# A change to a kernel

A Trainium2 kernel in Tile. Each change is traced through the code before it is run; then its result is given, and at the end why.

## The inputs

From the reference program:

~~~python
D_MODEL = 1024
BATCH = 1
SEQ = 1024
DEPTH = 1
HEAD_DIM = 64
NSA_HEADS = 8
NSA_KV = 2
NSA_GROUP = NSA_HEADS // NSA_KV
CMP_LEN = 32
CMP_STRIDE = 16
CMP_HIDDEN = 256
SEL_BLOCK = 64
SEL_TOPN = 8
SEL_Q_BLOCK = 64
NSA_WINDOW = 512
SWA_HEADS = 8
SWA_KV = 2
SWA_GROUP = SWA_HEADS // SWA_KV
SWA_WINDOW = 128
Q_BLOCK = 128
ROPE_THETA = 10000.0
LN_EPS = 1e-5
NEG_INF = -1e30
FORCE_SCORE = 1e9
NSA_WIDTH = NSA_HEADS * HEAD_DIM
SWA_WIDTH = SWA_HEADS * HEAD_DIM
NSA_KV_WIDTH = NSA_KV * HEAD_DIM
SWA_KV_WIDTH = SWA_KV * HEAD_DIM
DEEPNORM_ALPHA = (2 * DEPTH) ** 0.25
DEEPNORM_BETA = (8 * DEPTH) ** -0.25
IN_SPLITS = [NSA_WIDTH,
             2 * NSA_KV_WIDTH,
             2 * NSA_KV_WIDTH,
             2 * NSA_KV_WIDTH,
             3 * NSA_HEADS,
             NSA_WIDTH,
             SWA_WIDTH,
             2 * SWA_KV_WIDTH,
             SWA_WIDTH,
             2 * D_MODEL]
IN_WIDTH = sum(IN_SPLITS)
_drawn_inputs = setup_inputs
def setup_inputs(seed: int = 0) -> dict:
    key = jax.random.key(seed)
    ks = jax.random.split(key, 20)
    nrm = lambda k, shape, s: jax.random.normal(k, shape, jnp.float32) * s
    L = DEPTH
    x = jax.random.normal(ks[0], (BATCH, SEQ, D_MODEL), jnp.float32)
    c = jax.random.normal(ks[1], (BATCH, D_MODEL), jnp.float32)
    positions = (jnp.arange(SEQ, dtype=jnp.int32)[None, :]
                 + jax.random.randint(ks[2], (BATCH, 1), 0, 1024, dtype=jnp.int32))
    return {
        'x': x,
        'c': c,
        'positions': positions,
        'w_ada': nrm(ks[3], (L, D_MODEL, 3 * D_MODEL), 0.5 * D_MODEL ** -0.5),
        'b_ada': nrm(ks[4], (L, 3 * D_MODEL), 0.01),
        'w_in': nrm(ks[5], (L, D_MODEL, IN_WIDTH), D_MODEL ** -0.5),
        'cmp_pos_k': nrm(ks[6], (L, CMP_LEN, HEAD_DIM), 0.02),
        'cmp_w1_k': nrm(ks[7], (L, CMP_LEN * HEAD_DIM, CMP_HIDDEN), (CMP_LEN * HEAD_DIM) ** -0.5),
        'cmp_w2_k': nrm(ks[8], (L, CMP_HIDDEN, HEAD_DIM), CMP_HIDDEN ** -0.5),
        'cmp_pos_v': nrm(ks[9], (L, CMP_LEN, HEAD_DIM), 0.02),
        'cmp_w1_v': nrm(ks[10], (L, CMP_LEN * HEAD_DIM, CMP_HIDDEN), (CMP_LEN * HEAD_DIM) ** -0.5),
        'cmp_w2_v': nrm(ks[11], (L, CMP_HIDDEN, HEAD_DIM), CMP_HIDDEN ** -0.5),
        'sinks': nrm(ks[12], (L, SWA_HEADS), 0.5),
        'w_up_a': nrm(ks[13], (L, NSA_WIDTH, D_MODEL), DEEPNORM_BETA * NSA_WIDTH ** -0.5),
        'w_up_b': nrm(ks[14], (L, SWA_WIDTH, D_MODEL), DEEPNORM_BETA * SWA_WIDTH ** -0.5),
        'w_out': nrm(ks[15], (L, D_MODEL, D_MODEL), DEEPNORM_BETA * D_MODEL ** -0.5),
        'ln_g': 1.0 + nrm(ks[16], (L, D_MODEL), 0.01),
        'ln_b': nrm(ks[17], (L, D_MODEL), 0.01),
    }
def setup_inputs(seed=0):
    import zlib
    import numpy as np
    out = dict(_drawn_inputs(seed))
    spreads = {}
    factors = {'c': 3.258,
     'w_ada': 3.476,
     'b_ada': 8.0,
     'w_in': 3.229,
     'cmp_pos_k': 8.0,
     'cmp_w1_k': 8.0,
     'cmp_w2_k': 8.0,
     'cmp_pos_v': 49.325,
     'cmp_w1_v': 8.0,
     'cmp_w2_v': 8.0,
     'sinks': 200.0,
     'w_up_a': 4.79,
     'w_up_b': 4.254,
     'w_out': 3.147,
     'ln_g': 197.415,
     'ln_b': 192.958}
    for name, (base, spread) in spreads.items():
        noise = np.random.default_rng([zlib.crc32(name.encode()), seed]).standard_normal(out[name].shape)
        drawn = base * np.exp(spread * noise) if base else spread * noise
        out[name] = __import__('jax').numpy.asarray(drawn.astype(out[name].dtype))
    for name, factor in factors.items():
        out[name] = (out[name] * factor).astype(out[name].dtype)
    return out
~~~

## The kernel

This version passes the check below. Parts that the changes do not touch are left out, as marked.

~~~python
import math
from contextlib import ExitStack
import concourse.bass as bass
import concourse.tile as tile
from concourse import mybir
F32 = mybir.dt.float32
F32R = mybir.dt.float32r
BF = mybir.dt.bfloat16
F16 = mybir.dt.float16
I32 = mybir.dt.int32
AF = mybir.ActivationFunctionType
OP = mybir.AluOpType
AX = mybir.AxisListType
PSUM = bass.MemoryType.PSUM
DRAM = bass.MemoryType.DRAM
D = 1024
S = 1024
NT = 8
KT = 8
IN_W = 5144
OFF_QA, OFF_KV, OFF_ZA, OFF_QB, OFF_KVB, OFF_ZB, OFF_GM = 0, 512, 1304, 1816, 2328, 2584, 3096
NEG = -1e30
# ... lines 23 to 28 stand in the diff
WARM = 0
AHEAD = 4
PARTS = 4
TRB = (2, 3, 4, 5)
MS, PJ = (2, 3, 4), (6, 7)
ANCH, ANCHB = 9, 2
WARM2 = 1
ADA0 = 3
W0AT = 7
PEJ = 1
U0 = 6
CAT = 1
TPOOL, TCUT = 0, (256, 256)
MROW = 1
KEEP = 4
GPAD = 56
CW = 20
M0 = 0
TAB = 2
UACT = (2, 3, 4, 5, 6, 7)
# ... lines 49 to 52 left out
EU = 1
# ... lines 54 to 59 left out
ORD = {"a": (UP, UP), "b": (UP, UP)}
# ... lines 61 to 81 left out
        self.L, self.ids, self.n = L, ids, 0
    def tile(self, shape=(128, 512), dt=F32, **kw):
        self.n += 1
        return self.L.bank(self.ids[(self.n - 1) % len(self.ids)], shape, dt)
class Layer:
# ... lines 87 to 98 left out
    def pool(self, name, bufs=1, space=None, side=None):
        kw = dict(name=name, bufs=bufs, reuse_waits="tile")
        if space is not None:
            kw["space"] = space
        if side is not None:
            kw["side"] = side
        cm = self.tc.tile_pool(**kw)
        p = cm.__enter__()
        return p, cm
    def close(self, cm):
        cm.__exit__(None, None, None)
    def identities(self):
# ... lines 111 to 113 left out
        self.mhalf, self.onec, self.poff = (self.c.tile([128, 1], F32, name=n) for n in ("mhalf", "onec", "poff"))
# ... lines 115 to 120 left out
        nc.gpsimd.memset(self.poff, POFF)
    def consts(self):
# ... lines 123 to 127 left out
        self.mk = c.tile([128, 640], F32, name="mk")
        nc.gpsimd.memset(self.mk, 0.0)
        nc.gpsimd.affine_select(self.mk[:, 0:128], self.mk[:, 128:256], pattern=[[1, 128]], compare_op=OP.is_gt,
                                fill=NEG, base=0, channel_multiplier=-1)
        nc.gpsimd.affine_select(self.mk[:, 512:640], self.mk[:, 128:256], pattern=[[-1, 128]], compare_op=OP.is_ge,
                                fill=NEG, base=0, channel_multiplier=1)
        self.mkt = c.tile([128, 2, 128], F32, name="mkt")
        nc.gpsimd.affine_select(self.mkt[:, 0], self.mk[:, 128:256], pattern=[[1, 128]], compare_op=OP.is_ge,
                                fill=NEG, base=0, channel_multiplier=-1)
        nc.gpsimd.affine_select(self.mkt[:, 1], self.mk[:, 128:256], pattern=[[-1, 128]], compare_op=OP.is_gt,
                                fill=NEG, base=0, channel_multiplier=1)
        self.vis = c.tile([128, NT, 64], F32, name="vis")
        nc.gpsimd.memset(self.vis, 0.0)
        nc.gpsimd.affine_select(self.vis, self.vis, pattern=[[128, NT], [-16, 64]], compare_op=OP.is_ge, fill=NEG,
                                base=-31, channel_multiplier=1)
        nc.gpsimd.memset(self.vis[:, :, 63:64], NEG)
        self.forced = c.tile([128, NT, 16], F32, name="forced")
        nc.gpsimd.memset(self.forced, 1e9)
        for hf in range(2):
            f = self.forced[64 * hf:64 * hf + 64]
            nc.gpsimd.affine_select(f, f, pattern=[[-2, NT], [1, 16]], compare_op=OP.is_ge, fill=0.0, base=1 - hf,
                                    channel_multiplier=0)
            nc.gpsimd.affine_select(f, f, pattern=[[2, NT], [-1, 16]], compare_op=OP.is_ge, fill=NEG, base=hf,
# ... lines 151 to 166 left out
    def tables(self):
# ... lines 168 to 174 left out
        nc.vector.tensor_tensor(ang, pos[:, :, None].to_broadcast([128, 8, 32]),
                                fr[:, None, :].to_broadcast([128, 8, 32]), op=OP.mult)
        n = scr[:, 1]
        magic = 12582912.0
        nc.vector.tensor_scalar(n, ang, 1.0 / TWO_PI, magic, op0=OP.mult, op1=OP.add)
# ... lines 180 to 182 left out
        nc.vector.scalar_tensor_tensor(r, nf, -C1_2PI, af, op0=OP.mult, op1=OP.add)
        nc.vector.scalar_tensor_tensor(r, nf, -C2_2PI, r, op0=OP.mult, op1=OP.add)
        nc.vector.scalar_tensor_tensor(r, nf, -C3_2PI, r, op0=OP.mult, op1=OP.add)
# ... lines 186 to 188 left out
        nc.vector.scalar_tensor_tensor(ab, r, -1.0, r, op0=OP.mult, op1=OP.max)
        self.cos = c.tile([128, 8, 32], F32, name="cos")
        self.sin = c.tile([128, 8, 32], F32, name="sin")
        self.nsin = c.tile([128, 8, 32], F32, name="nsin")
        hp = su.tile([128, 1], F32, name="half_pi")
        nc.gpsimd.memset(hp, math.pi / 2)
        nc.scalar.activation(self.sin.rearrange("p a b -> p (a b)"), r, AF.Sin)
        nc.scalar.activation(self.cos.rearrange("p a b -> p (a b)"), ab, AF.Sin, bias=hp, scale=-1.0)
        nc.vector.tensor_scalar(self.nsin, self.sin, -1.0, None, op0=OP.mult)
        self.dump("cos", self.cos)
        self.dump("sin", self.sin)
# ... lines 200 to 221 left out
    def proj(self, ps, t, w, ks=range(KT), first=0, last=KT - 1):
# ... lines 223 to 228 left out
    def rope(self, dst, src, t, tp, eng, cos=None, sin=None):
        n = src.shape[1] // 64
        cos = self.cos if cos is None else cos
        sin = (self.nsin, self.sin) if sin is None else sin
        bufs = RB if tp is self.pe else 1
        a = tp.tile([128, 2 * n, 32], F32, name="rope_a", tag="rope_a", bufs=bufs)
        b = tp.tile([128, n, 2, 32], F32, name="rope_b", tag="rope_b", bufs=bufs)
        s4 = src.rearrange("p (h f j) -> p h f j", f=2, j=32)
        eng.tensor_tensor(a, src.rearrange("p (x j) -> p x j", j=32),
                          cos[:, t, None, :].to_broadcast([128, 2 * n, 32]), op=OP.mult)
        for f in range(2):
            eng.tensor_tensor(b[:, :, f, :], s4[:, :, 1 - f, :], sin[f][:, t, None, :].to_broadcast([128, n, 32]),
                              op=OP.mult)
        return self.nc.gpsimd.tensor_tensor(dst, a.rearrange("p x j -> p (x j)"),
                                            b.rearrange("p h f j -> p (h f j)"), op=OP.add).ins
# ... lines 244 to 264 left out
    def v_split(self, br, ps, tp):
# ... lines 266 to 268 left out
        nc.tensor.transpose(ps[:, :128], m[:, 0:1].to_broadcast([128, 128]), self.idf)
# ... lines 270 to 274 left out
        nc.vector.tensor_scalar(m[:, 3:4], m[:, 3:4], 2.0 ** 14, None, op0=OP.mult)
        inv = self.vinv[br]
        nc.vector.tensor_scalar(inv, m[:, 2:3], 2.0 ** -14, None, op0=OP.mult)
        for g in range(2):
            v = self.V[br][g]
            r = self.vr[br][:, :, g * 64:g * 64 + 64]
            nc.scalar.activation(v[:, :, 0:64], r, AF.Copy, scale=m[:, 3:4])
            nc.vector.scalar_tensor_tensor(v[:, :, 65:129], r, m[:, 3:4], v[:, :, 0:64], op0=OP.mult, op1=OP.subtract)
    def start(self):
# ... lines 284 to 295 left out
        for t in range(NT):
# ... lines 297 to 302 left out
            xt.append(su.tile([128, D], F32, name="x", tag="x", bufs=XB))
# ... lines 304 to 311 left out
        if ADA1 >= NT:
# ... lines 313 to 315 left out
        ps, wps = self.bank(7), self.bank(6)
# ... lines 317 to 322 left out
        nc.vector.tensor_tensor(csg, csg, crow, op=OP.mult)
# ... lines 324 to 337 left out
        def modulate(j):
# ... lines 339 to 352 left out
            else:
                run = ps[:, 0:256].rearrange("p (i c) -> p i c", i=2)
                ac = su.tile([128, 2, 128], F32, name="modacc", tag="modacc", bufs=2)
                nc.vector.tensor_scalar(run, wt[j][:, 0], self.ccol[:, 0:1], None, op0=OP.mult)
                for k in range(1, KT):
                    nc.vector.scalar_tensor_tensor(ac if k == KT - 1 else run, wt[j][:, k], self.ccol[:, k:k + 1],
                                                   run, op0=OP.mult, op1=OP.add)
# ... lines 360 to 362 left out
            if j in UACT:
                for i in range(2):
                    nc.scalar.activation(mc[:, i:i + 1], md[:, i:i + 1], AF.Identity,
                                         bias=bcol[:, 8 * i + j:8 * i + j + 1])
# ... lines 367 to 369 left out
        def make_u(j, mc, parts=1, which=None):
            n = S // parts
            for i in range(parts) if which is None else which:
                tok = slice(i * n, i * n + n)
                l = lnT[:, j, tok]
                if j in UACT:
                    nc.scalar.activation(l, l, AF.Identity, bias=mc[:, 0:1], scale=mc[:, 1:2])
                else:
                    nc.vector.tensor_scalar(l, l, mc[:, 1:2], mc[:, 0:1], op0=OP.mult, op1=OP.add)
# ... lines 379 to 382 left out
        for t in range(NT):
            warm(WARM2)
            x_ = xt[t]
            while len(ln) < min(NT, t + AHEAD):
                ln.append(self.ln_start(xt[len(ln)], len(ln) in ACT_STATS, su))
            nm, rstd, nb = ln[t]
            if t not in DVE_NORM:
                nc.scalar.activation(x_, x_, AF.Identity, bias=nb, scale=rstd)
            else:
                norm = nc.vector.tensor_scalar(x_, x_, nm, rstd, op0=OP.add, op1=OP.mult).ins
# ... lines 393 to 431 left out
        for j in range(KT):
            if j + 2 < KT:
                ready(j + 2)
            for t in range(NT - 1):
                first(j, t)
        for j in range(KT):
            first(j, NT - 1)
        self.acc1 = acc
    def ln_start(self, x, act, p):
        nc = self.nc
        v = p.tile([128, 8], F32, name="lnv", tag="lnv", bufs=8)
        nm, ss, rstd, nb = (v[:, i:i + 1] for i in range(4))
        if act:
            jk = p.tile([128, D], BF, name="lnjk", tag="scr")
            nc.scalar.activation(jk, x, AF.Identity, scale=-1.0 / D, accum_out=nm)
            nc.scalar.activation(jk, x, AF.Square, bias=nm, accum_out=ss)
            nc.gpsimd.tensor_scalar(ss, ss, 1.0 / D, None, op0=OP.mult)
            self.rstd(rstd, ss)
        else:
            st = p.tile([128, 2, 6], F32, name="lnst", tag="lnst", bufs=3)
            for i in range(2):
                nc.vector.bn_stats(st[:, i, :], x[:, i * 512:(i + 1) * 512])
            with self.tc.high_priority(HP):
                nc.vector.bn_aggr(v[:, 6:8], st)
            self.rstd(rstd, v[:, 7:8])
            nc.gpsimd.tensor_scalar(nm, v[:, 6:7], -1.0, None, op0=OP.mult)
        nc.gpsimd.tensor_tensor(nb, nm, rstd, op=OP.mult)
        return nm, rstd, nb
# ... lines 460 to 462 left out
    def evac_c1(self, t, pss, tp, trp):
        nc = self.nc
        raws = []
        for i, ps in enumerate(pss):
            kr = tp.tile([128, 128], F32, name="kr", tag="kr", bufs=4)
            vraw = tp.tile([128, 128], F32, name="vraw", tag="vraw", bufs=4)
            add = self.rope(kr, ps[:, 0:128], t + i, tp, nc.vector)
# ... lines 470 to 472 left out
            raws.append((kr, vraw))
# ... lines 474 to 494 left out
    def kv_tail(self, t, rows, br, tp, trp, eng):
        kr = tp.tile([128, 128], F32, name="kr2", tag="kr", bufs=4 if tp is self.pe else 2)
        self.rope(kr, rows, t, tp, eng)
# ... lines 498 to 502 left out
    def new_kv(self, ps, br, vp):
        self.K[br] = [p.tile([128, 2, 1024], F32R, name=f"K{br}{g}") for g, p in enumerate(ps)]
        if len(self.K) == 2:
            for x in self.K:
                self.V[x] = [p.tile([128, 1088], F16, name=f"V{x}{g}") for g, p in enumerate(ps)]
                self.V[x] = [v[:, :NT * VW].rearrange("p (t c) -> p t c", c=VW) for v in self.V[x]]
        self.new_v(br, vp)
    def new_v(self, br, vp):
        self.vinv[br] = self.c2.tile([128, 1], F32, name="vinv" + br)
        self.vr[br] = vp.tile([128, NT, 128], F32, name="vr" + br, tag="vr" + br)
        self.vm[br] = vp.tile([128, NT], F32, name="vm" + br)
    def fixed_kv(self, br, es=None):
        nc = self.nc
        for g in range(2):
            nc.gpsimd.memset(self.V[br][g][:, :, 64:65], 1.0)
            dst = self.K[br][g][64:128, 1, :]
            if br == "w":
                nc.gpsimd.tensor_copy(dst.rearrange("p (a b) -> p a b", a=8),
                                      self.ew[64:128, None, :].to_broadcast([64, 8, 128]))
            else:
                nc.gpsimd.tensor_copy(dst, es[64:128, :])
    def compress(self, cp, hp):
# ... lines 525 to 529 left out
        for v, nm in enumerate("kv"):
            prow = cp.tile([16, 128], F32, name="prow", tag="prow")
# ... lines 532 to 536 left out
            w2 = cp.tile([128, 2, 128], F32, name="w2", tag="w2")
# ... lines 538 to 550 left out
            rows = cp.tile([128, 512], F32, name="hrow", tag="hrow")
# ... lines 552 to 557 left out
            hs = cp.tile([128, 2, 127], F32, name="hs", tag="hs")
            hb = cp.tile([128, 2], F32, name="hbias", tag="hbias", bufs=2)
            nc.vector.tensor_tensor(hs, turned[:, 0:2, 1:128], h2[:, :, 0:127], op=OP.add)
            nc.vector.tensor_tensor(hb, turned[:, 0:2, 0], h2[:, :, 127], op=OP.add)
            if v == 0:
                h = cp.tile([128, 2, 126], F32, name="hidk", tag="hid")
            else:
                h = cp.tile([128, 2, 2, 128], F32, name="hidv", tag="hid")
                nc.gpsimd.memset(h, 0.0)
            for f in range(2):
                sg = cp.tile([128, 128], F32, name="hsg", tag="hsg", bufs=2)
                nc.scalar.activation(sg[:, :127], hs[:, f], AF.Sigmoid, bias=hb[:, f:f + 1])
                src = rawap(hs, f * 127, [[64, 2], [1, 63]])
                sgc = sg.rearrange("p (g c) -> p g c", g=2)[:, :, 0:63]
                if v == 0:
                    nc.vector.scalar_tensor_tensor(h[:, f, :].rearrange("p (g c) -> p g c", g=2), src, hb[:, f:f + 1],
                                                   sgc, op0=OP.add, op1=OP.mult)
                else:
                    for r in range(2):
                        nc.vector.scalar_tensor_tensor(h[:, f, :, r * 64:r * 64 + 63], src, hb[:, f:f + 1], sgc,
                                                       op0=OP.add, op1=OP.mult)
            yield 0
            if v == 0:
# ... lines 581 to 583 left out
                kc = cp.tile([128, 2, 64], F32, name="kc")
# ... lines 585 to 598 left out
def mix(a, b, share=1.0):
    ta = tb = 0.0
    for x in a:
        ta += x or 0
        while b is not None and tb < ta * share:
            try:
                tb += next(b) or 0.02
            except StopIteration:
                b = None
    if b is not None:
        for _ in b:
            pass
class Att:
    def __init__(self, L, q, work):
        self.L, self.q, self.w = L, q, work
        self.ms, self.st, self.av = Banks(L, MS), Banks(L, ST), Banks(L, (5,))
        nc = L.nc
        self.nc = nc
        self.U = {}
        self.qbt = []
        for i in range(2):
            q = work.tile([128, 4, 128], F32R, name=f"qbt{i}")
# ... lines 621 to 626 stand in the diff
    def rows_off(self, i):
        if not self.off[i]:
            self.nc.gpsimd.tensor_copy(self.qbt[i][:, :, 64:80],
                                       self.L.mk[:, 128:129, None].to_broadcast([128, 4, 16]))
            self.off[i] = True
    def C(self, u):
        L, nc, w = self.L, self.nc, self.w
        side, g, qt = u
        st = self.U[u] = {}
# ... lines 636 to 642 stand in the diff
        (nc.gpsimd.tensor_copy if QL == 2 else nc.scalar.copy)(qbt[:, :, 0:64], q)
        yield 0
# ... lines 645 to 673 stand in the diff
            nc.gpsimd.affine_select(pc, pc, pattern=[[0, 4], [-16, 64]], compare_op=OP.is_ge, fill=0.0, base=-31,
                                    channel_multiplier=1)
# ... lines 676 to 689 stand in the diff
        else:
            self.rows_off(self.n % 2)
        yield 0
# ... lines 693 to 699 stand in the diff
        for j in range(2):
            self.last.append(L.mm(oc[:, 2 * j:2 * j + 2, :].rearrange("p h d -> p (h d)"), pT[:, j, :], L.vcb[:, g, :],
                             True, True).ins)
        nc.vector.tensor_tensor(q, oc, self.gate(u, 0)[:, :, None].to_broadcast([128, 4, 64]), op=OP.mult)
        yield 0.45
    def gate(self, u, i):
        side, g, qt = u
        return self.L.gts[:, qt, g * 12:(g + 1) * 12].rearrange("p (h r) -> p h r", r=3)[:, :, i]
    def branches(self, u):
        side, g, qt = u
        if side == "b":
            return [("b", list(range(max(0, qt - 1), qt + 1)))]
        return [("s", list(range(qt + 1))), ("w", list(range(max(0, qt - 4), qt + 1)))]
    def M(self, u):
        L, nc, w = self.L, self.nc, self.w
        side, g, qt = u
        st = self.U[u]
        qa, qbt = st["qa"], st["qbt"]
        brs = self.branches(u)
        mx = w.tile([128, 4, 8], F32, name="mx", tag="mx", bufs=2)[:, :, :6].rearrange("p h (b c) -> p h b c", c=3)
        nc.gpsimd.memset(mx, -3e38)
        if side == "b":
            nc.gpsimd.tensor_copy(mx[:, :, g, 2], L.sink[:, g * 4:g * 4 + 4])
        for bi, (br, kts) in enumerate(brs):
# ... lines 724 to 732 left out
            for a, b, hs in groups:
                ps = self.ms.tile()
                for i, h in enumerate(hs):
                    self.last.append(L.mm(ps[:, i * (b - a):(i + 1) * (b - a)], qa[:, h * 128:h * 128 + 128],
                                     L.K[br][g][:, 0, k0 + a:k0 + b], True, True).ins)
                for i, h in enumerate(hs):
                    parts = []
                    if br == "s" and qt >= 4:
                        d = min(b, n - 128)
                        parts.append((a, d, st["sel"][:, (k0 + a) // 64:(k0 + d) // 64, None].to_broadcast(
                            [128, (d - a) // 64, 64])))
                        if b == n:
                            parts.append((d, b, L.mk[:, 512:640]))
                    elif br == "s" or (br == "w" and qt < 4) or (br == "b" and qt == 0):
                        parts.append((a, b, L.mk[:, 640 - n + a:640 - n + b]))
                    elif br == "w":
                        parts.append((a, b, L.mk[:, a:b]))
                    else:
                        parts.append((a, b, rawap(L.mk, 0, [[512, 2], [1, 128]])))
                    for c, d, m in parts:
                        if d == c:
                            continue
                        jk = w.tile([128, 512], BF, name="jk", tag="jk")
                        src, o = ps[:, i * (b - a) + c - a:i * (b - a) + d - a], jk[:, :d - c]
                        if len(m.shape) == 3:
                            src = src.rearrange("p (x y) -> p x y", x=m.shape[1])
                            o = o.rearrange("p (x y) -> p x y", x=m.shape[1])
                        nc.vector.tensor_tensor_reduce(o, src, m, 1.0, -3e38, OP.add, OP.max,
                                                       mx[:, h, g if side == "b" else bi, slots[h]:slots[h] + 1])
                        slots[h] += 1
                yield 0.22 * (b - a) * len(hs) / 512
        nc.vector.tensor_reduce(qbt[:, :, 80:82], mx, axis=AX.X, op=OP.max, negate=True)
# ... lines 765 to 771 stand in the diff
            self.last.append(nc.tensor.transpose(tr[:, h, :], qbt[:, h, :], L.idr).ins)
        qb = st["qb"] = w.tile([128, 512], F32R, name="qb", tag="qb", bufs=2)
        nc.scalar.copy(qb, tr.bitcast(F32).rearrange("p h t -> p (h t)"))
        yield 0.25
    def score(self, u, br, kt):
        L, nc, w = self.L, self.nc, self.w
        side, g, qt = u
        st = self.U[u]
        ps = self.st.tile()
        cols = slice(kt * 128, kt * 128 + 128)
        L.mm(ps, L.K[br][g][:, 0, cols], st["qa"], True, False)
        L.mm(ps, L.K[br][g][:, 1, cols], st["qb"], False, True)
        e = w.tile([128, 512], F32, name="e", tag="e", bufs=EB)
        edge = (br == "w" and kt == qt - 4) or (br == "b" and kt == qt - 1)
# ... lines 786 to 794 stand in the diff
        self.flip = getattr(self, "flip", 0) + 1
        eng = nc.vector if self.flip % FLIP == 0 else nc.gpsimd
        eng.tensor_tensor(pl, e, ph, op=OP.subtract)
        return ph, pl
    def weigh(self, u, br, tiles, first, last, av):
        L = self.L
        todo = []
        for kt, ph, pl in tiles[::-1]:
            v = L.V[br][u[1]][:, kt, :]
            for h in range(4):
                o = av[:, h * 65:h * 65 + 65]
                hs = slice(h * 128, h * 128 + 128)
                todo += [(o, pl[:, hs], v[:, 0:65]), (o, ph[:, hs], v[:, 0:65]), (o[:, 0:64], ph[:, hs], v[:, 65:129])]
        r = None
        for i, (o, p, v) in enumerate(todo):
            first_, last_ = first and i == 0, last and i == len(todo) - 1
            if r is None:
                r = L.mm(o, p, v, first_, last_)
            else:
# ... lines 814 to 816 left out
    def combine(self, u, bi, av):
        L, nc, w = self.L, self.nc, self.w
        side, g, qt = u
# ... lines 820 to 822 left out
        d = self.U[u]["es"][:, 1] if side == "b" else self.gate(u, bi + 1)
        nc.vector.tensor_tensor(cf[:, 0], a[:, :, 64], d, op=OP.add if side == "b" else OP.mult)
        nc.vector.reciprocal(cf[:, 1], cf[:, 0])
        cb = cf[:, 1, :, None].to_broadcast([128, 4, 64])
        if side == "a":
            s = w.tile([128, 4, 64], F32, name="osum", tag="osum", bufs=2)
            nc.vector.tensor_tensor(s, a[:, :, 0:64], cb, op=OP.mult)
            nc.gpsimd.tensor_tensor(q, q, s, op=OP.add)
        else:
            nc.vector.scalar_tensor_tensor(q, a[:, :, 0:64], L.vinv["b"], cb, op0=OP.mult, op1=OP.mult)
        if bi == len(self.branches(u)) - 1:
            nc.sync.dma_start(L.osp["ab".index(side) * 2 + g, :, qt, :], self.q.pop(u))
    def run(self, units, fill, ratio, values):
        L = self.L
# ... lines 837 to 841 left out
        def feed(dt):
            nonlocal filled, spent, took
            took += dt
            if side == "b":
                r = ratio["b"] * max(0.0, fill.time - filled) / max(5.0, need(units) - took)
            else:
                r = ratio[side]
            spent += dt * r
            while filled < spent:
                if anchors:
                    with L.tc.issue_after(anchors[max(0, len(anchors) - (ANCHB if side == "b" else ANCH))]):
                        d = fill.step()
                elif spent > 6.0:
                    with L.tc.issue_after(self.last[max(0, len(self.last) - 10)]):
                        d = fill.step()
                else:
                    d = fill.step()
                if d is None:
                    filled = spent
                else:
                    filled += d
        steps = []
        for u in units:
            for bi, (br, kts) in enumerate(self.branches(u)):
                for kt in kts:
                    steps.append((u, bi, br, kt, kt == kts[0], kt == kts[-1]))
        first = {}
        for i, s in enumerate(steps):
            first.setdefault(s[0], i)
        ends = [first[u] for u in units[1:]] + [len(steps)]
        gens = {}
        def get(f, u):
            if (f, u) not in gens:
                fill.need(u, f == self.M)
                gens[f, u] = [f(u), 0]
            return gens[f, u]
# ... lines 878 to 883 stand in the diff
            want = est * k // n
            while s[1] < want:
                s[1] += 1
                try:
# ... lines 888 to 893 stand in the diff
        finish(self.C, units[1])
        finish(self.M, units[0])
        av = None
        si = 0
        emitted = {}
        groups = []
        for i, s in enumerate(steps):
            if groups and len(groups[-1]) < GRP and steps[groups[-1][0]][:2] == s[:2]:
                groups[-1].append(i)
            else:
                groups.append([i])
        for gi, grp in enumerate(groups):
            u, bi = steps[grp[0]][:2]
            ui = units.index(u)
            side = "e" if ui < EU else u[0]
            n = ends[ui] - first[u]
            while si <= groups[min(gi + 1, len(groups) - 1)][-1]:
                su = steps[si][0]
                finish(self.M, su)
                emitted[si] = self.score(su, steps[si][2], steps[si][3])
# ... lines 914 to 923 stand in the diff
            w = self.weigh(u, br, [(steps[i][3], *emitted.pop(i)) for i in grp], fst, lst, av)
            anchors.append(w.ins)
            feed(0.54 * len(grp))
# ... lines 927 to 935 stand in the diff
class Fill:
    def __init__(self, units, q, wide, bufs):
        self.units, self.rows, self.bufs = units, {}, bufs
        self.qf, self.wide = q, wide
        self.chunks = [units[i] for i in range(0, len(units), 8)]
        self.nq = self.nd = 0
        self.time = len(self.chunks) * 21.1 + 21.1 + len(wide) * 10.4
        self.kv = self.kv_gen = None
        self.kv_done = False
        self.g = self.gen()
    def gen(self):
        while True:
            if self.nq < len(self.chunks) and 8 * self.nq + 8 - self.nd <= self.bufs:
                u = self.chunks[self.nq]
                self.nq += 1
                yield from self.qf(u[0], u[1], self.rows)
            elif self.kv_gen is not None:
                g, self.kv_gen = self.kv_gen, None
                yield from g
# ... lines 955 to 959 left out
    def step(self):
        return next(self.g)
    def need(self, u, kv):
        while u not in self.rows and not kv:
            assert self.step() is not None
        while u[0] == "b" and kv and not self.kv_done:
            assert self.step() is not None
    def done(self, u):
        self.nd += 1
        if u == self.units[NT - 1]:
            self.kv_gen = self.kv()
    def rest(self):
        while self.step() is not None:
            pass
def run_layer(L):
    tc, nc, I = L.tc, L.nc, L.I
    w_in = I["w_in"].rearrange("l d c -> (l d) c")
    L.c, c_cm = L.pool("const")
    pu, pu_cm = L.pool("u")
    L.uH = pu.tile([128, KT, S], F32R, name="uH")
    L.uL = pu.tile([128, KT, S], F32R, name="uL")
    L.c2, c2_cm = L.pool("const2", side="right")
    L.gts = L.c2.tile([128, NT, 24], F32, name="gts")
    L.kcd = L.c2.tile([128, 2, 2, 64], F32R, name="kcd")
    L.vcb = L.c2.tile([128, 2, 128], F32, name="vcb")
    L.sink = L.c2.tile([128, 32], F32, name="sink")[:, :8]
    L.spill = tc.dram_tile([24, 128, S], F32, name="gm_raw")
    L.osp = tc.dram_tile([4, 128, NT, 256], F32, name="o_raw")
    L.pb, pb_cm = L.pool("banks", 1, space=PSUM)
    L.rawp, rawp_cm = L.pool("w1raw", 3, side="right")
    L.wp, wp_cm = L.pool("w1", 4, side="right")
# ... lines 991 to 996 stand in the diff
    wp, w_cm = L.pool("w", 10)
    rp, r_cm = L.pool("wraw", 3)
    rp.tile([128, 8], F32, name="pad", bufs=1)
    L.K, L.V, L.vr, L.vm, L.vinv = {}, {}, {}, {}, {}
    flip = [0]
    def eng():
        flip[0] += 1
        return nc.gpsimd if flip[0] % 2 else nc.vector
    def chunk(w_src, n, nk=KT, eng=eng):
# ... lines 1006 to 1016 stand in the diff
    pe, pe_cm = L.pool("evac", 1)
    L.pe = pe
    L.w1p, w1p_cm = L.pool("w1t", 3, side="right")
    cp, cp_cm = L.pool("cmp", 1, side="right")
    es = vp.tile([128, 1024], F32, name="es", tag="vrw")
    L.block_rows(es)
    L.new_kv((k0, k1), "s", vp)
    L.new_kv((k0, k1), "w", vp)
    L.kv2 = cp.tile([128, 2, 1040], F32, name="kv2")
    L.ksr = pe.tile([128, NT, 128], F32, name="ksr")
    L.hl0 = {}
    pj = Banks(L, PJ)
    def q_chunk(side, g, rows):
        w = chunk(L.w_in_src((OFF_QA if side == "a" else OFF_QB) + g * 256, 256), 256, eng=lambda: nc.gpsimd)
        yield 0
        for t in ORD[side][g]:
            a = pj.tile()
            for k in range(KT):
# ... lines 1035 to 1041 stand in the diff
    for t in range(0, NT, 2):
        with tc.issue_after(ready[0]), tc.issue_after(ready[1]), tc.issue_after(ready[2]):
            add = L.evac_c1(t, acc[t:t + 2], pe, tr)
    with tc.issue_after(add):
        L.fixed_kv("s", es)
        L.fixed_kv("w")
    def c2():
        cj = Banks(L, (2, 3, 6))
        for t in range(NT):
            a = cj.tile()
            L.proj(a[:, :N2], t, w2)
            yield 3.0
            L.evac_c2(t, a, pe, tr)
            L.sel_keys(t, pe, tr)
    units = [(s, g, t) for s in "ab" for g in range(2) for t in ORD[s][g]]
    fill = Fill(units, q_chunk, [], QB)
    def c2_q():
        yield from c2()
        while units[3] not in fill.rows:
            yield fill.step()
    mix(c2_q(), L.compress(cp, (4, 5)), CMIX)
    def values():
        for br in "sw":
            L.v_split(br, A.ms.tile(), vp)
        for i, br in ((1, "s"), (2, "w")):
            gv = rawap(L.gts, i, [[3, NT * 8]])
            nc.vector.tensor_scalar(gv, gv, L.vinv[br], None, op0=OP.mult)
            nc.vector.reciprocal(gv, gv)
        L.close(vp_cm)
# ... lines 1071 to 1090 left out
    for cm in (cp_cm, w1p_cm, pe_cm):
        L.close(cm)
    wk, wk_cm = L.pool("work", 1, side="right")
    A = Att(L, fill.rows, wk)
    fill.wide = [gm_block(b, wk) for b in [*range(16, 24), *range(16)][:24 - KEEP]]
    fill.time += len(fill.wide) * 10.4
    kvb = []
    def kv_b():
        p, cm = L.pool("kvb")
        kvb.append(cm)
        L.new_v("b", p)
        L.K["b"], L.V["b"] = ([x[br][0] for br in "sw"] for x in (L.K, L.V))
        w = chunk(L.w_in_src(OFF_KVB, 256), 256, eng=lambda: nc.gpsimd)
        yield 0
        for t in range(NT):
            a = pj.tile()
            for k in range(KT):
                L.proj(a[:, :256], t, w, ks=[k])
                yield 0.33
            nc.scalar.copy(L.vr["b"][:, t], a[:, 128:256])
            L.v_max("b", t)
            L.kv_tail(t, a[:, 0:128], "b", p, A.ms, nc.vector)
        L.v_split("b", A.ms.tile(), p)
# ... lines 1114 to 1120 stand in the diff
    yL = py.tile([128, 8, S], F32R, name="yL")
    wk, wk_cm = L.pool("work2", 2, side="right")
    ps, yt = Banks(L, (0, 1, 2, 3)), Banks(L, (4, 5, 6))
    os = [wk.tile([128, NT, 256], F32, name="o", tag="o", bufs=2) for i in range(4)]
    def y_trans():
        for fb in range(8):
            o, f = os[fb // 2], fb % 2
            if f == 0:
                for th in range(2):
                    nc.sync.dma_start(o[:, th * 4:th * 4 + 4], L.osp[fb // 2, :, th * 4:th * 4 + 4])
            for th in range(2):
                cols = slice(th * 512, th * 512 + 512)
                z = wk.tile([128, 512], F32, name="z", tag="z", bufs=5)
                nc.sync.dma_start(z, L.spill[16 + fb, :, cols])
                sg = wk.tile([128, 512], F32, name="zsg", tag="zsg", bufs=3)
                nc.scalar.activation(sg, z, AF.Silu)
                tp = yt.tile()
                for i in range(4):
                    nc.tensor.transpose(tp[:, i * 128:(i + 1) * 128],
                                        o[:, th * 4 + i, f * 128:(f + 1) * 128], L.idf)
                nc.vector.tensor_tensor(sg, tp, sg, op=OP.mult)
# ... lines 1142 to 1150 left out
    for cm in (wk_cm, c2_cm):
        L.close(cm)
    pg, pg_cm = L.pool("gateb", side="right")
    gateb = pg.tile([128, D + GPAD], F32, name="gateb")[:, :D]
    wo0, wo0_cm = L.pool("wo0", 8, side="right")
    wor, wor_cm = L.pool("wor", 2, side="right")
# ... lines 1157 to 1159 left out
    wk, wk_cm = L.pool("work3", 2, side="right")
# ... lines 1161 to 1163 left out
    def gate_steps():
        for i in range(2):
            cols = slice(2 * D + i * 512, 2 * D + i * 512 + 512)
            ga = wk.tile([128, 512], F32, name="gacc", tag="gacc", bufs=1)
            for k in range(KT):
                raw = wor.tile([128, 512], F32, name="raw", tag="raw")
                nc.sync.dma_start(raw, wa[k * 128:(k + 1) * 128, cols])
                if k == 0:
                    nc.vector.tensor_scalar(ga, raw, L.ccol[:, 0:1], None, op0=OP.mult)
                else:
                    nc.vector.scalar_tensor_tensor(ga, raw, L.ccol[:, k:k + 1], ga, op0=OP.mult, op1=OP.add)
                yield 0
            a = ps.tile()
            L.mm(a, L.onec.to_broadcast([128, 128]), ga, True, True)
# ... lines 1178 to 1181 left out
    ps = Banks(L, range(8))
    for j in range(KT):
        ws = []
        for i, nm in enumerate("ab"):
# ... lines 1186 to 1189 left out
            ws.append(w)
        for th in range(2):
            tok = slice(th * 512, th * 512 + 512)
            sg = []
            for i in range(2):
# ... lines 1195 to 1204 left out
                nc.vector.tensor_tensor(s, a, s, op=OP.mult)
                sg.append(s)
# ... lines 1207 to 1209 left out
            next(gs, None)
# ... lines 1211 to 1216 left out
    for cm in (wk_cm, py_cm, r_cm, w_cm):
        L.close(cm)
    fo, fo_cm = L.pool("final", side="right")
    x = I["x"].rearrange("a (t p) d -> (a t) p d", p=128)
    o = L.out.rearrange("a (t p) d -> (a t) p d", p=128)
    z = fo.tile([128, NT, D], F32, name="z")
    for t in range(NT):
        nc.sync.dma_start(z[:, t, :], x[t])
        nc.gpsimd.tensor_scalar(z[:, t, :], z[:, t, :], ALPHA, None, op0=OP.mult)
# ... lines 1226 to 1230 left out
    st = fo.tile([128, NT, 3, 6], F32, name="stats")
    ws = [ws0, [L.load_w(wo_src(1), k, 512, wor, wo1, eng()) for k in range(KT)]]
    def residual(t, c0, n, a, i, add):
        zc = z[:, t, c0:c0 + n]
        tmp = fo.tile([128, n], F32, name="gt", tag="gt", bufs=3)
        nc.vector.tensor_tensor(tmp, a[:, :n], gateb[:, c0:c0 + n], op=OP.mult)
        add.tensor_tensor(zc, zc, tmp, op=OP.add)
        nc.vector.bn_stats(st[:, t, i, :], zc)
    def norm(t, parts, cuts):
        mv = fo.tile([128, 2], F32, name="mv", tag="mv", bufs=2)
        nc.vector.bn_aggr(mv, st[:, t, 0:parts])
        rstd = fo.tile([128, 1], F32, name="rstd", tag="rstd", bufs=3)
        nc.vector.tensor_scalar(rstd, mv[:, 1:2], LN_EPS, None, op0=OP.add)
        nc.gpsimd.tensor_tensor(rstd, rstd, L.mhalf, op=OP.pow)
        r = fo.tile([128, D], F32, name="res", tag="res", bufs=2)
        n = D // cuts
        for i in range(cuts):
            c = slice(i * n, i * n + n)
            nc.vector.scalar_tensor_tensor(r[:, c], z[:, t, c], mv[:, 0:1], lg[:, c], op0=OP.subtract, op1=OP.mult)
            nc.vector.scalar_tensor_tensor(r[:, c], r[:, c], rstd, lb[:, c], op0=OP.mult, op1=OP.add)
# ... lines 1251 to 1253 left out
        L.proj(early[t], t, ws[0], ks=range(KT - 1))
    for t in range(NT):
# ... lines 1256 to 1262 left out
    for t in range(NT - 1):
# ... lines 1264 to 1267 left out
    t = NT - 1
# ... lines 1269 to 1275 left out
    for cm in (wo1_cm, fo_cm, wor_cm, wo0_cm, pg_cm, pb_cm, pu_cm, c_cm):
        L.close(cm)
# ... lines 1278 to 1281 left out
        L = Layer(ctx, tc, ins, aps[len(names)], dbg)
# ... lines 1283 to 1286 left out
def kernel(**inputs):
# ... lines 1288 to 1294 left out
    for name in _INS:
        a = _np.ascontiguousarray(inputs[name])
        arrays[f"in_{name}_dram"] = a
        args.append(nc.dram_tensor(f"in_{name}_dram", a.shape, _mybir.dt.from_np(a.dtype), kind="ExternalInput").ap())
    for i, (shape, dtype) in enumerate(_OUTS):
        dt = _mybir.dt.from_np(_np.dtype(dtype))
        args.append(nc.dram_tensor(f"out_{i}_dram", shape, dt, kind="ExternalOutput").ap())
# ... lines 1302 to 1306 left out
~~~

## The check

Each version is built for the chip and then run in the instruction-level simulator with its race detector on. The run must end, and the outputs must be finite and agree with the reference within bounds. A version can fail by a data race, a semaphore race, a deadlock, NaN or inf, wrong values, a read of memory that it has not written, or a refusal by the build. The simulator fills memory that was never written with NaN and refuses most reads of bytes that still belong to an earlier tile. Tile gives a tile its slot at its first write; tiles of one tag take their slots in the order in which the code first writes them, while other ready work may be reordered; a deadlock over slots is found when the kernel is built.

## Change 1, to the kernel above

~~~diff
--- before.py
+++ after.py
@@ -23,6 +23,8 @@
 LN_EPS = 1e-5
 ALPHA = 2.0 ** 0.25
 POFF = math.log(16.0)
+SCALE = 0.125
+EORD = (1,0,1)
 XB = 8
 HP = 200
 QB = 12
@@ -621,6 +623,7 @@
             nc.gpsimd.tensor_copy(q.rearrange("p h d -> p (h d)"), L.mk[:, 128:129].to_broadcast([128, 512]))
             self.qbt.append(q)
         self.p0 = work.tile([128, 128], F32, name="p0")[:, :68]
+        self.wx, self.wx_cm = L.pool("sidea", 1, side="right")
         nc.gpsimd.memset(self.p0, 0.0)
         self.n, self.last = 0, []
         self.off = [True, True]
@@ -636,7 +639,20 @@
         q = self.q[u].rearrange("p (h d) -> p h d", h=4)
         qat = w.tile([128, 4, 2, 64], F32R, name="qat", tag="qat")
         self.n += 1
-        qbt = st["qbt"] = self.qbt[self.n % 2]
+        if side == "a":
+            qbt = self.qbt[self.n % 2]
+        else:
+            if len(self.qbt) == 2:
+                L.close(self.wx_cm)
+                self.wx, self.wx_cm = L.pool("sideb", 1, side="right")
+                self.qbt.append(self.wx.tile([128, 4, 128], F32R, name="qbt2"))
+                nc.gpsimd.tensor_copy(self.qbt[2].rearrange("p h d -> p (h d)"), L.mk[:, 128:129].to_broadcast([128, 512]))
+                self.rows_off(0), self.rows_off(1)
+                self.nb = 0
+            qbt = self.qbt[(1, 2, 0)[self.nb % 3]]
+            st["n"] = self.nb
+            self.nb += 1
+        st["qbt"] = qbt
         nc.scalar.copy(qat[:, :, 0, :], q)
         (nc.gpsimd if QL else nc.vector).tensor_tensor(qat[:, :, 1, :], q, qat.bitcast(F32)[:, :, 0, :],
                                                        op=OP.subtract)
@@ -645,29 +661,32 @@
         tr = self.ms.tile([128, 4, 128], F32R)
         for h in range(4):
             self.last.append(nc.tensor.transpose(tr[:, h, :], qat[:, h].rearrange("p a d -> p (a d)"), L.idr).ins)
-        qa = st["qa"] = w.tile([128, 512], F32R, name="qa", tag="qa", bufs=3)
+        if side == "b" and st["n"] % 4 == 1:
+            qa = self.wx.tile([128, 512], F32R, name="qa3", tag="qa3")
+        else:
+            qa = w.tile([128, 512], F32R, name="qa", tag="qa", bufs=3)
+        st["qa"] = qa
         nc.scalar.copy(qa, tr.bitcast(F32).rearrange("p h t -> p (h t)"))
         yield 0.25
         if side == "b":
-            self.rows_off(self.n % 2)
             return
         sc = self.ms.tile([128, 4, 2, 64])
         for h in range(4):
             self.last.append(L.mm(sc[:, h].rearrange("p i c -> p (i c)"), qa[:, h * 128:h * 128 + 128],
                              L.kcd[:, g].rearrange("p i c -> p (i c)"), True, True).ins)
-        t = w.tile([128, 4, 64], F32, name="cs", tag="cs")
+        t = self.wx.tile([128, 4, 64], F32, name="cs", tag="cs")
         nc.vector.tensor_tensor(t, sc[:, :, 1, :], L.vis[:, qt, None, :].to_broadcast([128, 4, 64]), op=OP.add)
         nc.vector.tensor_tensor(t, t, sc[:, :, 0, :], op=OP.add)
-        sm = w.tile([128, 4, 8], F32, name="csm", tag="csm", bufs=2)[:, :, :4]
+        sm = self.wx.tile([128, 4, 8], F32, name="csm", tag="csm", bufs=2)[:, :, :4]
         nc.vector.tensor_reduce(sm[:, 0], t, axis=AX.X, op=OP.max)
         (nc.gpsimd if CM else nc.vector).tensor_tensor(t, t, sm[:, 0, :, None].to_broadcast([128, 4, 64]), op=OP.subtract)
         e = t
-        nc.scalar.activation(e, t, AF.Exp)
+        nc.scalar.activation(e, t, AF.Exp, scale=SCALE)
         yield 0.45
         nc.vector.tensor_reduce(sm[:, 1], e, axis=AX.X, op=OP.add)
         nc.vector.reciprocal(sm[:, 2], sm[:, 1])
         nc.gpsimd.tensor_tensor(e, e, sm[:, 2, :, None].to_broadcast([128, 4, 64]), op=OP.mult)
-        pc = w.tile([128, 4, 64], F32, name="cp", tag="cp")
+        pc = self.wx.tile([128, 4, 64], F32, name="cp", tag="cp")
         nc.vector.scalar_tensor_tensor(pc.rearrange("p h c -> p (h c)"), e.rearrange("p h c -> p (h c)"), TINY,
                                        e.rearrange("p h c -> p (h c)"), op0=OP.is_ge, op1=OP.mult)
         if qt == 0:
@@ -676,14 +695,14 @@
         yield 0
         if qt >= 4:
             nc.vector.tensor_reduce(self.p0[:, 1:64], pc[:, :, 0:63].rearrange("p h c -> p c h"), axis=AX.X, op=OP.add)
-            im = w.tile([128, 4, 16], F32, name="imp", tag="imp")
+            im = self.wx.tile([128, 4, 16], F32, name="imp", tag="imp")
             nc.vector.tensor_reduce(im[:, 0], self.p0[:, 0:64].rearrange("p (j i) -> p j i", i=4), axis=AX.X, op=OP.add)
             nc.gpsimd.tensor_tensor(im[:, 0], im[:, 0], rawap(self.p0, 4, [[4, 16]]), op=OP.add)
             nc.gpsimd.tensor_tensor(im[:, 1], im[:, 0], L.forced[:, qt], op=OP.add)
-            m8 = w.tile([128, 40], F32, name="m8", tag="m8")[:, :8]
+            m8 = self.wx.tile([128, 40], F32, name="m8", tag="m8")[:, :8]
             nc.vector.max(m8, im[:, 1])
             nc.vector.match_replace(im[:, 2], m8, im[:, 1], -3e38)
-            sel = st["sel"] = w.tile([128, 16], F32, name="sel", tag="sel", bufs=3)
+            sel = st["sel"] = self.wx.tile([128, 16], F32, name="sel", tag="sel", bufs=3)
             nc.vector.tensor_scalar(sel, im[:, 2], -2e38, NEG, op0=OP.is_gt, op1=OP.mult)
             nc.gpsimd.tensor_copy(qbt[:, :, 64:80], sel[:, None, :].to_broadcast([128, 4, 16]))
             self.off[self.n % 2] = False
@@ -693,7 +712,7 @@
         tp = self.ms.tile([128, 2, 128])
         for j in range(2):
             self.last.append(nc.tensor.transpose(tp[:, j, :], pc[:, 2 * j:2 * j + 2, :].rearrange("p h c -> p (h c)"), L.idf).ins)
-        pT = w.tile([128, 2, 128], F32, name="pT", tag="pT")
+        pT = self.wx.tile([128, 2, 128], F32, name="pT", tag="pT")
         nc.scalar.copy(pT, tp)
         yield 0.25
         oc = self.ms.tile([128, 4, 64])
@@ -765,7 +784,7 @@
         if side == "b":
             es = st["es"] = w.tile([128, 2, 4], F32, name="esink", tag="esink", bufs=3)
             nc.gpsimd.tensor_tensor(es[:, 0], L.sink[:, g * 4:g * 4 + 4], qbt.bitcast(F32)[:, :, 80 + g], op=OP.add)
-            nc.scalar.activation(es[:, 1], es[:, 0], AF.Exp, bias=L.poff)
+            nc.scalar.activation(es[:, 1], es[:, 0], AF.Exp, bias=L.poff, scale=SCALE)
         yield 0
         tr = self.ms.tile([128, 4, 128], F32R)
         for h in range(4):
@@ -786,9 +805,9 @@
         if kt == qt or edge:
             nc.vector.tensor_tensor(e.rearrange("p (h q) -> p h q", h=4), ps.rearrange("p (h q) -> p h q", h=4),
                                     L.mkt[:, int(edge), None, :].to_broadcast([128, 4, 128]), op=OP.add)
-            nc.scalar.activation(e, e, AF.Exp, bias=L.poff)
+            nc.scalar.activation(e, e, AF.Exp, bias=L.poff, scale=SCALE)
         else:
-            nc.scalar.activation(e, ps, AF.Exp, bias=L.poff)
+            nc.scalar.activation(e, ps, AF.Exp, bias=L.poff, scale=SCALE)
         ph = w.tile([128, 512], F16, name="ph", tag="ph", bufs=PB)
         pl = w.tile([128, 512], F16, name="pl", tag="pl", bufs=PB)
         nc.scalar.copy(ph, e)
@@ -878,6 +897,11 @@
         def finish(f, u):
             for dt in get(f, u)[0]:
                 feed(dt)
+        def all_but(f, u):
+            s = get(f, u)
+            while s[1] < 3:
+                s[1] += 1
+                feed(next(s[0]))
         def part(f, u, k, n):
             s = get(f, u)
             est = (8 if u[0] == "a" else 3) if f == self.C else 3 + MX * sum(-(-len(x[1]) // 4) for x in self.branches(u))
@@ -888,6 +912,16 @@
                     feed(next(s[0]))
                 except StopIteration:
                     s[1] = 1 << 30
+        def jobs(ui):
+            b = 2 * NT
+            if ui == b - 2:
+                return [(finish, self.C, b + 1, 0)]
+            if ui == b - 1:
+                return [(finish, self.M, b, -6), (finish, self.C, b + 2, -3), (all_but, self.M, b + 1, -1)]
+            if ui >= b:
+                e = EORD
+                return [(finish, self.M, ui + 1, e[0]), (all_but, self.M, ui + 2, e[1]), (finish, self.C, ui + 3, e[2])]
+            return []
         side = "start"
         finish(self.C, units[0])
         values()
@@ -914,10 +948,12 @@
                 si += 1
                 feed(0.43)
             k = grp[-1] - first[u] + 1
-            if ui + 1 < len(units):
+            if ui < 2 * NT - 1:
                 part(self.M, units[ui + 1], k, n)
-            if ui + 2 < len(units):
                 part(self.C, units[ui + 2], k, n)
+            for f, g, x, w in jobs(ui):
+                if x < len(units) and k == (w if w > 0 else n + w):
+                    f(g, units[x])
             if steps[grp[0]][4]:
                 av = self.av.tile()
             br, fst, lst = steps[grp[0]][2], steps[grp[0]][4], steps[grp[-1]][5]
@@ -927,9 +963,8 @@
             if lst:
                 self.combine(u, bi, av)
             if k == n:
-                if ui + 1 < len(units):
+                if ui < 2 * NT - 1:
                     finish(self.M, units[ui + 1])
-                if ui + 2 < len(units):
                     finish(self.C, units[ui + 2])
                 self.U.pop(u)
                 fill.done(u)
@@ -991,6 +1026,7 @@
     L.su, su_cm = L.pool("start")
     L.start()
     nc.sync.dma_start(L.sink, bass.AP(tensor=I["sinks"].tensor, offset=I["sinks"].offset, ap=[[0, 128], [1, 8]]))
+    nc.gpsimd.tensor_scalar(L.sink, L.sink, 1.0 / SCALE, None, op0=OP.mult)
     acc = L.acc1
     for cm in (su_cm, wp_cm, rawp_cm):
         L.close(cm)
@@ -1006,11 +1042,6 @@
         return [L.load_w(w_src, k, n, rp, wp, eng()) for k in range(nk)]
     w2 = chunk(L.w_in_src(OFF_KV + N1, N2), N2)
     qp, qp_cm = L.pool("q")
-    L.qcos = qp.tile([128, 8, 32], F32, name="qcos")
-    qsin = qp.tile([128, 2, 8, 32], F32, name="qsin")
-    L.qsin = (qsin[:, 0], qsin[:, 1])
-    for o, x in ((L.qcos, L.cos), (L.qsin[0], L.nsin), (L.qsin[1], L.sin)):
-        nc.scalar.mul(o, x, 0.125)
     k1, k1_cm = L.pool("kv1")
     k0, k0_cm = L.pool("kv0")
     vp, vp_cm = L.pool("vrows")
@@ -1035,7 +1066,7 @@
                 L.proj(a[:, :256], t, w, ks=[k])
                 yield 0.33
             q = qp.tile([128, 256], F32, name="q", tag="q", bufs=QB)
-            L.rope(q, a[:, :256], t, qp, nc.vector, L.qcos, L.qsin)
+            L.rope(q, a[:, :256], t, qp, nc.vector)
             rows[side, g, t] = q
     tr = Banks(L, (0, 1))
     ready = L.low
@@ -1114,7 +1145,7 @@
     fill.kv = kv_b
     A.run(units, fill, RATIO, values)
     fill.rest()
-    for cm in (wk_cm, kvb[0], k0_cm, k1_cm, qp_cm):
+    for cm in (A.wx_cm, wk_cm, kvb[0], k0_cm, k1_cm, qp_cm):
         L.close(cm)
     py, py_cm = L.pool("y")
     yH = py.tile([128, 8, S], F32R, name="yH")
~~~

### Trace

1. The diff in order.
 - Constants `SCALE = 0.125` and `EORD` are added.
 - `Att.__init__` opens a right-side pool `sidea` as `self.wx`.
 - `C` picks `qbt` by side. The first side-b call closes `sidea`, opens `sideb`, allocates `qbt2`, calls `self.rows_off(0), self.rows_off(1)`, and sets the counter `nb`.
 - `qa3` is a new tag in `sideb`. The per-unit `rows_off` of side b is removed.
 - The tags `cs`, `csm`, `cp`, `imp`, `m8`, `sel` and `pT` move to `self.wx`.
 - The Exp calls for compressed scores, sinks and score tiles gain `scale=SCALE`.
 - `run` gains `all_but` and `jobs`, and the old `part`/`finish` calls stop at `ui < 2 * NT - 1`.
 - `L.sink` is multiplied by 8. The scaled rope tables are dropped and q uses the plain ones.
 - `A.wx_cm` joins the closing list.

2. Scaling. Does every use of q see the missing factor? Raw scores are now 8 times larger. `M` takes the raw maximum into `mx`, negates it into columns 80:82, and `score` adds it in the second matmul, so Exp computes exp(0.125·(s − m) + POFF). The sink enters `mx` as 8·sink, and `es[:, 0]` is 8·sink − m, again multiplied by 0.125. The compressed branch subtracts its raw maximum and then scales. Masks of -1e30 become -1.25e29, which still gives zero. The ScalarE skill page gives `func(scale * in + bias)`, so bias is not scaled. The algebra closes.

3. `L.sink` is written by a DMA and then multiplied in place by GpSimd in SBUF. Tile orders the pair through the tile's accesses, and the operand is SBUF, which GpSimd may use. This closes.

4. Which `qbt` belongs to which unit? `self.n` starts at 0 and rises before use, so unit 0 has n = 1 and `qbt[1]`, unit 14 has n = 15 and `qbt[1]`, and unit 15 has n = 16 and `qbt[0]`. On side b, `(1, 2, 0)[nb % 3]` gives unit 16 `qbt[1]`, unit 17 `qbt[2]`, and unit 18 `qbt[0]`. Unit 16 overwrites the buffer of unit 14, whose M ended before unit 14 was scored. The rotation itself is sound.

5. What do the rows 64:80 hold? In `C` of a side-a unit with qt >= 4, `nc.gpsimd.tensor_copy(qbt[:, :, 64:80], sel...)` writes the selection mask, and `self.off[self.n % 2] = False`. `UP` is on a line left out. Its name, and `jobs` counting back 6 steps from the end of unit 15, point to ascending qt, so unit 15 has qt = 7 and n = 13. `C` of unit 15 therefore fills `qbt[0]` rows 64:80 and leaves `off[0]` False.

6. When does `C` of unit 16 begin? At ui = 14, `ui < 2 * NT - 1` is 14 < 15, so `part(self.M, units[15], k, n)` and then `part(self.C, units[16], k, n)` run. Unit 14 has qt = 6: 7 tiles of "s" and 5 of "w", so n = 12. For C of side b, est = 3 and `want = 3 * k // 12`, which first reaches 1 at k = 4 (or the next group end). That first `next` runs the whole body up to `yield 0`, including the close, `qbt2` and both `rows_off` calls.

7. How far is M of unit 15 by then? Its est is 3 + MX·(2 + 2), and it has been advanced to one third of it at k = 4. MX and the group layout are left out. With four heads, 1024 "s" columns and 512-column banks there are eight "s" yields, then the "w" yields, the reduce, `yield 0`, and only then `nc.tensor.transpose(tr[:, h, :], qbt[:, h, :], L.idr)`. MX = 4 gives est 19 and 6 steps; MX = 8 gives 35 and 11. The transposes stay ahead for any est that tracks the step count. They are traced at later k or at `finish(self.M, units[15])`.

8. Does `rows_off(0)` then strike a live buffer? `off[0]` is False, so GpSimd copies zeros from `mk[:, 128:129]` into `qbt[0][:, :, 64:80]`. In program order this falls after unit 15's selection copy and before its transposes. Tile honours exactly that order: the transposes read zeros. In the version before, `rows_off(self.n % 2)` touched only the side-b unit's own buffer. No later line restores the rows.

9. What follows? `score` of unit 15 uses `qb` against `K["s"][g][64:128, 1]`, where `fixed_kv` put the block rows. With zeros there, unselected blocks receive no NEG. The maximum in column 80, however, was taken by `tensor_tensor_reduce` with `st["sel"]`, over selected keys only. So an unselected key can have s − m > 0.

10. How large? q and k come from `w_in` at 3.229 times its draw and a modulation enlarged through `c` (3.258) and `w_ada` (3.476). If the modulated input has spread about 3, q and k are near 10 and scaled logits near 100. Half of the 16 blocks are dropped, chosen by the compressed branch, in 128 rows and four heads. An excess above log(65504/16) = 8.3 makes `ph` in F16 infinite, and one above about 86 makes `e` infinite. Then `pl = e - ph` is −inf or inf − inf, and the matmul into `av` gives NaN. Smaller excesses give finite wrong rows. Both are certain enough that some row of unit 15 is spoiled.

11. Second place: `sel` now lives in `sidea`, which C of unit 16 closes while M of unit 15 may still have "s" groups reading it. Tile's releases depend on all accessors, and whether this holds for reads traced after a close is not printed. It stays a possible read of replaced bytes or a refusal.

12. Side b's `qa` slots: `qa3` serves nb = 1 and 5, with three slots for the rest. `jobs` prepares three units ahead, and four live `qa` tiles fit 3 + 1. `finish(self.M, su)` covers a job whose k is skipped. This closes.

13. Weighing: the zeroing of unit 15's mask rows follows from program order and is not timing dependent. The `sel` lifetime is only possible. The expected first symptom is an overflow of Exp or of the F16 copy into inf and NaN, with finite wrong values the next likeliest.

Verdict before the run: it produces NaN or inf (chance of passing: 7 in 100).

### Result

The version produced NaN or inf.

~~~text
NonfiniteError: dt.float32@bank1_8640_set:[[512, 128], [1, 512]]_acted has 16 nonfinite elements, 0.0244140625%
~~~

## Trying a fix

Steps 5 to 10 found this: `rows_off(0)` clears unit 15's mask rows before its transposes. The message's 16 nonfinite of 128 x 512 elements, 0.0244140625%, fit `e` overflowing in `score`; that `bank1` is a score bank is likely. The clear must follow unit 15's M; so should step 11's close.

~~~diff
--- before.py
+++ after.py
@@ -643,11 +643,13 @@
             qbt = self.qbt[self.n % 2]
         else:
-            if len(self.qbt) == 2:
+            if self.n == 2 * NT + 1:
+                self.rows_off(1)
+                self.nb = 0
+            elif len(self.qbt) == 2:
                 L.close(self.wx_cm)
                 self.wx, self.wx_cm = L.pool("sideb", 1, side="right")
                 self.qbt.append(self.wx.tile([128, 4, 128], F32R, name="qbt2"))
                 nc.gpsimd.tensor_copy(self.qbt[2].rearrange("p h d -> p (h d)"), L.mk[:, 128:129].to_broadcast([128, 512]))
-                self.rows_off(0), self.rows_off(1)
-                self.nb = 0
+                self.rows_off(0)
             qbt = self.qbt[(1, 2, 0)[self.nb % 3]]
             st["n"] = self.nb
~~~

C of unit 16 has n = 17 and clears only `qbt[1]`, which it uses. C of unit 17 comes at k = n of unit 14, after the scoring loop has run `finish(self.M, su)` for unit 15, so the selection mask is transposed and `sel` read before the clear and the close. No pool grows. A later fault in side b's rotation or its job order could still be hidden behind this one; that is the main doubt. Chance of passing: 82 in 100.

The patched version passed the check.

The run confirms that the overflow is gone once `rows_off(0)` and the pool switch come with C of unit 17; the patched version was not run on a chip. The patch cures the fault. It gives up preparing `qbt2` and `sideb` as early as C of unit 16. No run shows that step 11's doubt was a fault. That `bank1` is a score bank rests on the left-out `ST`.

## Why change 1 failed

Program order over one buffer decides the case: Tile keeps a read behind the write that precedes it in the code, so a clear traced before `M`'s transposes is what they read. This comes from the code and Tile's ordering. Before the change, each side-b `C` cleared only the `qbt` it had just taken. A chip would compute the same wrong scores; it is not a checker objection (not run).

The trace in hindsight. The forecast was right, by the right cause: step 8 decided it, steps 9 and 10 carried it to the overflow.

Step 12 is false twice. "`qa3` serves nb = 1 and 5": with 16 side-b units, `st["n"] % 4 == 1` holds for 1, 5, 9 and 13. "`finish(self.M, su)` covers a job whose k is skipped": it runs only `M`, which reads `self.U[u]`, set in `C`; a skipped `C` job is not covered.

Steps 5 to 7 rest on left-out lines (`UP`, `MX`, `GRP`, `groups`), and the logit size in step 10 is an estimate; the overflow shows only that some scaled excess passed about 86. As to the doubt of step 11 about `sel`: the failing version reported no such read, and the patched version closes `sidea` only after `M` of unit 15 has been traced.

To carry over. When buffer clearing moves from per-use to a one-time setup in a software-pipelined kernel, check for each buffer cleared whether an earlier unit has filled it but not yet traced its last read.
